# A change to a kernel

A Trainium2 kernel in raw Bass. Each change is traced through the code before it is run; then its result is given, and at the end why.

## The inputs

From the reference program:

~~~python
D_MODEL = 1024
BATCH = 1
SEQ = 256
DEPTH = 2
CTX_LEN = 256
GRID_W = 64
N_MOD = 9
D_FF = 2816
EPS = 1e-6
A_HEADS = 4
A_HEAD_DIM = 128
A_WIDTH = A_HEADS * A_HEAD_DIM
MLSTM_CHUNK = 128
CONV_W = 3
B_GROUPS = 4
B_GROUP_DIM = 128
B_WIDTH = B_GROUPS * B_GROUP_DIM
SGU_CHUNK = 128
EVEN_IN = 4 * A_WIDTH + 4 * A_HEADS + 2 * B_WIDTH
EVEN_MIX = A_WIDTH + B_WIDTH
C_HEADS = 16
C_KV_HEADS = 4
C_GROUP = C_HEADS // C_KV_HEADS
C_HEAD_DIM = 64
WINDOW = 128
ATTN_BLOCK = 128
ODD_QKV = (C_HEADS + 2 * C_KV_HEADS) * C_HEAD_DIM
ROPE_BASE = 10000.0
N_EVEN = (DEPTH + 1) // 2
N_ODD = DEPTH // 2
f32 = jnp.float32
DEPTH_2 = 1
N_ATTN_HEADS = 16
QK_NOPE_DIM = 64
QK_ROPE_DIM = 32
V_HEAD_DIM = 64
Q_LORA_RANK = 384
KV_LORA_RANK = 256
ROPE_THETA = 10000.0
Q_BLOCK = 128
ATTN_SCALE = (QK_NOPE_DIM + QK_ROPE_DIM) ** -0.5
N_SSD_HEADS = 16
SSD_HEAD_DIM = 64
SSD_GROUPS = 2
HEADS_PER_GROUP = N_SSD_HEADS // SSD_GROUPS
SSD_STATE = 128
SSD_CONV = 5
SSD_CHUNK = 128
FFN_CONV = 3
def setup_inputs(seed=0):
    out = dict(first_inputs(seed))
    for name, value in second_inputs(seed + 1).items():
        if name != "x":
            out[name + "_2"] = value
    return out
def setup_inputs(seed=0):
    import zlib
    import numpy as np
    out = dict(_drawn_inputs(seed))
    spreads = {}
    factors = {'mlstm_norm': 8.0,
     'sgu_norm': 6.77,
     'sgu_b': 3.428,
     'attn_sink': 25.867,
     'q_norm_2': 8.0,
     'ssd_conv_b_2': 5.676,
     'ssd_d_2': 7.098,
     'ffn_conv_b_2': 8.0}
    for name, (base, spread) in spreads.items():
        noise = np.random.default_rng([zlib.crc32(name.encode()), seed]).standard_normal(out[name].shape)
        drawn = base * np.exp(spread * noise) if base else spread * noise
        out[name] = __import__('jax').numpy.asarray(drawn.astype(out[name].dtype))
    for name, factor in factors.items():
        out[name] = (out[name] * factor).astype(out[name].dtype)
    return out
~~~

## The kernel

This version passes the check below. Parts that the changes do not touch are left out, as marked.

~~~python
from contextlib import ExitStack
import numpy as np
import concourse.bass as bass
from concourse import mybir
ALU = mybir.AluOpType
ACT = mybir.ActivationFunctionType
AX = mybir.AxisListType
F32 = mybir.dt.float32
F32R = mybir.dt.float32r
P = 128
D = 1024
KD = D // P
SEQ = 256
TOK = 2 * SEQ
TT = TOK // P
# ... lines 16 to 18 left out
KF = F // P
N_MOD = 9
N_MOD_2 = 6
HEADS = 4
HEAD = 128
W_A = HEADS * HEAD
GROUPS_B = 4
W_B = GROUPS_B * P
# ... lines 27 to 29 left out
ROPE_BASE = 10000.0
GRID_W = 64
# ... lines 32 to 39 left out
S_HEADS = 16
S_DIM = 64
S_GROUPS = 2
S_STATE = 128
S_PER = S_HEADS // S_GROUPS
D_INNER = S_HEADS * S_DIM
# ... lines 46 to 81 left out
    col = (np.arange(SEQ) % GRID_W).astype(np.float32)
    n_freq = C_DIM // 4
    inv = np.float32(ROPE_BASE) ** (-np.arange(n_freq, dtype=np.float32) / np.float32(n_freq))
# ... lines 85 to 91 left out
    inv = np.float32(ROPE_BASE) ** (-np.arange(0, axis, 2, dtype=np.float32) / np.float32(axis))
# ... lines 93 to 102 left out
class Line:
    def __init__(self, semaphore):
        self.semaphore, self.count, self.steps, self.passed = semaphore, 0, [], {}
    def wait(self, *marks):
        for m in marks:
# ... lines 108 to 112 left out
            if self.passed.get(id(m.semaphore), 0) < m.value:
                self.passed[id(m.semaphore)] = m.value
                self.steps.append((None, m.semaphore, m.value))
    def do(self, emit, *after, counted=True):
        self.wait(*after)
        if counted:
            self.count += 1
            self.steps.append((emit, self.semaphore, 1))
        else:
            self.steps.append((emit, None, 0))
        return Mark(self.semaphore, self.count)
    def load(self, out, in_, semaphore, value, *after):
        self.wait(*after)
        self.steps.append((lambda e: e.dma_start(out, in_), semaphore, 16))
        return Mark(semaphore, value)
    def last(self):
        return Mark(self.semaphore, self.count)
# ... lines 130 to 137 left out
class Buffers:
    def __init__(self, buffers):
        self.free = [(b, ()) for b in buffers]
    def take(self):
        return self.free.pop(0)
    def give(self, buffer, *marks):
        self.free.append((buffer, marks))
class Chunk:
    pass
class Program:
    def __init__(self, nc, dram, mem, sems, order):
        self.nc, self.dram, self.mem, self.sems = nc, dram, mem, sems
# ... lines 150 to 155 stand in the diff
        self.chunks = {}
        self.raw_free = [None] * RAW_SLOTS
        self.split_free = [None] * SPLIT_SLOTS
# ... lines 159 to 163 left out
    def tt(self, out, a, b, op, *after, line=None):
        return (line or self.DVE).do(lambda e: e.tensor_tensor(out, a, b, op), *after)
    def copy(self, out, a, *after):
        return self.DVE.do(lambda e: e.tensor_copy(out, a), *after)
    def ts(self, out, a, s1, s2, op0, op1, *after):
        if op1 is None:
            return self.DVE.do(lambda e: e.tensor_scalar(out, a, s1, None, op0), *after)
        return self.DVE.do(lambda e: e.tensor_scalar(out, a, s1, s2, op0, op1), *after)
    def stt(self, out, a, s, b, op0, op1, *after):
        return self.DVE.do(lambda e: e.scalar_tensor_tensor(out=out, in0=a, scalar=s, in1=b, op0=op0, op1=op1),
                           *after)
    def act(self, out, in_, func, *after, **kw):
        return self.ACT.do(lambda e: e.activation(out, in_, func, **kw), *after)
    def mm(self, out, lhs, rhs, start, stop, *after, counted=False):
        return self.PE.do(lambda e: e.matmul(out, lhs, rhs, start=start, stop=stop, skip_group_check=True),
                          *after, counted=counted)
    def turn(self, out, in_, *after, counted=False):
        ident = self.mat("ident")[0:in_.shape[0], 0:in_.shape[0]]
# ... lines 182 to 186 left out
        return self.mm(out, wl, xh, False, stop, counted=counted)
# ... lines 188 to 190 left out
    def vec(self, name, i=0, n=1):
        at = VECTORS[name][0] + i
        return self.mem["vectors"][:, at:at + n]
    def mat(self, name):
        at = MATRICES.index(name) * P
        return self.mem["matrices"][:, at:at + P]
    def barrier(self):
        marks = [x.last() for x in (self.PE, self.ACT, self.DVE, self.POOL) if x.count]
        for x in (self.PE, self.ACT, self.DVE, self.POOL, self.SP):
            x.wait(*marks)
        return marks
    def load_ahead(self):
        while self.loaded < len(self.order):
            i = self.loaded
            name, at, width, _ = self.order[i]
# ... lines 206 to 213 left out
            c.landed = self.SP.load(raw, self.dram[name][at, :, 0:width], self.sems["raw"][slot],
# ... lines 215 to 218 left out
        name, at, width, parts = self.order[i]
# ... lines 220 to 228 left out
        c.ready = self.split(c.hi, c.lo, c.raw, c.landed, self.split_free[s])
        self.raw_free[slot] = c.ready
    def next_chunk(self, name, at, width, parts=True):
# ... lines 232 to 265 left out
    def side_step(self, n=1):
        for _ in range(n):
            if not self.side:
                return
            name, k, sec, q, pair, dest, bias, _ = self.side.pop(0)
            chunk = self.next_chunk(name, k + sec * 4 + q, CHUNK, parts=False)
            w = chunk.raw.rearrange("p (k n) -> p k n", k=KD)
            bank, free = self.banks.take()
            for kt in range(KD):
                g = kt % 4
                m = self.mm(bank[32 * g:32 * g + 32, 0:256], self.mem["silu_c"][:, pair, kt, :], w[:, kt, :],
                            kt < 4, kt >= 4, chunk.ready, free, self.silu_c_ready, counted=kt == KD - 1)
            self.done_with(chunk, m)
            row, row_free = self.temps.take()
            m = self.act(row[:, 0:256], bank[:, 0:256], ACT.Copy, m, row_free)
            self.banks.give(bank, m)
            self.end_side()
            self.side_open = (row, m, dest, bias, sec * KD + 2 * q)
    side_open = None
    def end_side(self):
        if self.side_open is None:
            return
        row, ready, dest, bias, at = self.side_open
        self.side_open = None
        bank, free = self.banks.take()
        for j in range(2):
            m = self.mm(bank[:, 2 * j:2 * j + 2], row[:, j * P:(j + 1) * P], self.mat("sum_groups")[:, 0:2],
                        True, True, ready, free, counted=j == 1)
        self.temps.give(row, m)
        m = self.tt(dest[:, at:at + 2, :], bank[:, 0:4].rearrange("p (j s) -> p j s", j=2),
                    self.vec(bias[0], bias[1] + at, 2).unsqueeze(2).broadcast_to((P, 2, 2)), ALU.add, m)
        self.banks.give(bank, m)
    def section(self, dest, sec, op, value):
        view = dest[:, sec * KD:(sec + 1) * KD, :]
        return self.ts(view, view, value, None, op, None, self.DVE.last())
    def finish_side(self):
# ... lines 302 to 361 stand in the diff
    def project(self, name, at, ktiles, cols, n, sources, ready, finish, first=True, last=True,
                banks=None, tokens=False, col0=0):
        chunk = self.next_chunk(name, at, ktiles * cols)
# ... lines 365 to 367 left out
        for t in range(cols // P):
            bank, free = self.banks.take() if banks is None else banks[t]
            for k in range(ktiles):
                c = slice(t * P, (t + 1) * P)
                xh, xl = sources(k)
                m = self.mm3(bank[:, 0:n], (hi[:, k, c], lo[:, k, c]), (xh, xl), first and k == 0,
                             last and k == ktiles - 1, chunk.ready, free, ready[k] if ready else None,
                             counted=k == ktiles - 1)
            out.append((bank, m))
        self.done_with(chunk, m)
        if last:
# ... lines 379 to 381 left out
    def project_group(self, specs, n, sources, ready):
        opened = []
        for name, at, cols, finish in specs:
            chunk = self.next_chunk(name, at, KD * cols)
            parts = [x.rearrange("p (k n) -> p k n", k=KD) for x in (chunk.hi, chunk.lo)]
# ... lines 387 to 397 left out
        for _, _, banks, finish in opened:
            for t, (bank, m) in enumerate(banks):
                finish(t, bank, m)
    def project_tokens(self, name, at, ktiles, cols, tiles, sources, ready, finish, view=None):
# ... lines 402 to 404 left out
        for pair in range(len(tiles) // 2):
            bank, free = self.banks.take()
            for j in range(2):
                tt = tiles[2 * pair + j]
                for k in range(ktiles):
                    xh, xl = sources(k, tt)
                    m = self.mm3(bank[:, j * cols:(j + 1) * cols], (xh, xl), (hi[:, k, :], lo[:, k, :]), k == 0,
                                 k == ktiles - 1, chunk.ready, free, ready[k] if ready else None,
                                 counted=k == ktiles - 1)
            if pair == len(tiles) // 2 - 1:
                self.done_with(chunk, m)
            finish(pair, bank, m)
    def n_parts(self, k, n=TOK):
        return self.mem["n_hi"][:, k, 0:n], self.mem["n_lo"][:, k, 0:n]
    def add_gated(self, bank, m, k, gate, n, final=True):
        h = self.mem["h"]
        for s in range(n // SEQ):
            at = slice(s * SEQ, (s + 1) * SEQ)
            e = self.stt(h[:, k, at], bank[:, at], gate(k, s), h[:, k, at], ALU.mult, ALU.add, m)
        self.banks.give(bank, e)
        self.h_ready[k] = e
# ... lines 426 to 432 stand in the diff
        t, free = self.temps.take()
        m = self.act(t[:, 0:n], g_bank[:, 0:n], ACT.Silu, g_mark, free)
        self.banks.give(g_bank, m)
        m = self.tt(t[:, 0:n], t[:, 0:n], u_bank[:, 0:n], ALU.mult, m, u_mark)
        self.banks.give(u_bank, m)
        return t, m
    def hidden(self, w_in, w_out, n, ready, gate, finish):
        a_hi, a_lo = self.mem["a_hi"], self.mem["a_lo"]
# ... lines 441 to 447 stand in the diff
        def gated(j, found):
            t, m = gate(j, n, *found[0], *found[1])
            slot = self.a_next % A_SLOTS
# ... lines 451 to 454 left out
        def outward(half):
            tiles = list(range(half * (KF // 2), (half + 1) * (KF // 2)))
            parts = [tiles[0:6], tiles[6:11]]
            for q in range(D // 256):
                banks = None
                for i, part in enumerate(parts):
                    at = w_out[1] + (half * (D // 256) + q) * 2 + i
                    banks = self.project(w_out[0], at, len(part), 256, n,
# ... lines 463 to 465 left out
                                         first=i == 0, last=i == 1,
                                         banks=None if banks is None else [(b, mk) for b, mk in banks])
            for j in tiles:
                self.a_free[placed[j][0]] = self.PE.last()
        half = KF // 2
        found = [{}, {}]
        self.side_step()
# ... lines 473 to 479 left out
        for j in range(half + 1, KF):
            inward(j)
        outward(1)
# ... lines 483 to 491 stand in the diff
        sb = mem["stage"][:, 4 * P:8 * P].rearrange("c (g p) -> c g p", g=GROUPS_B)
        src = lambda k: self.n_parts(k)
        src_t = lambda k, tt: (mem["n_hi"][:, k, tt * P:(tt + 1) * P], mem["n_lo"][:, k, tt * P:(tt + 1) * P])
        def conv(base, out):
            def finish(t, bank, m):
                tile = base + t
                x, free = self.temps.take()
                xv = x[:, :].rearrange("p (s t) -> p s t", s=2)
                bv = bank[:, :].rearrange("p (s t) -> p s t", s=2)
                w = lambda tap: self.vec("conv", tap * 8 + tile)
                m = self.act(x[:, :], bank[:, :], ACT.Copy, m, free, scale=w(1))
                m = self.stt(xv[:, :, 1:SEQ], bv[:, :, 0:SEQ - 1], w(0), xv[:, :, 1:SEQ], ALU.mult, ALU.add, m)
                m = self.stt(xv[:, :, 0:SEQ - 1], bv[:, :, 1:SEQ], w(2), xv[:, :, 0:SEQ - 1], ALU.mult, ALU.add, m)
                self.banks.give(bank, m)
                m = self.act(out[:, tile % 4, :], x[:, :], ACT.Silu, m)
                self.temps.give(x, m)
            return finish
# ... lines 509 to 521 left out
        small = mem["small"]
        gates = small[:, 0:TT * 16].rearrange("p (t g) -> p t g", t=TT)
        gate_marks = []
        def store_gates(pair, bank, m):
            e = self.tt(gates[:, 2 * pair:2 * pair + 2, :], bank[:, 0:32].rearrange("p (t g) -> p t g", t=2),
                        self.vec("gate_b", 0, 16).unsqueeze(1).broadcast_to((P, 2, 16)), ALU.add, m)
            self.banks.give(bank, e)
            gate_marks.append(e)
# ... lines 530 to 538 left out
                self.banks.give(bank, m)
            self.project_tokens("even_in", 10 + c, KD, 256, range(TT), src_t, ready, store_vb)
        ss = small[:, 64:64 + TT]
        for tt in range(TT):
# ... lines 543 to 549 stand in the diff
        n_read = self.PE.last()
        for g in range(GROUPS_B):
            bank, free = self.banks.take()
            for tt in range(TT):
                m = self.mm(bank[:, tt * P:(tt + 1) * P], vb[:, tt, g * P:(g + 1) * P], ws_t[:, g, :], True, True,
                            m2, tables, free, counted=tt == TT - 1)
            t, free = self.temps.take()
            m = self.stt(t[:, :].rearrange("p (t c) -> p t c", t=TT), bank[:, :].rearrange("p (t c) -> p t c", t=TT),
                         self.vec("sgu", g), sb[:, g, :].unsqueeze(1).broadcast_to((P, TT, P)), ALU.mult, ALU.add,
                         m, free)
            self.banks.give(bank, m)
            m = self.tt(t[:, :], t[:, :], u_t[:, g, :], ALU.mult, m, self.ACT.last())
            m = self.split(mem["n_hi"][:, 4 + g, :], mem["n_lo"][:, 4 + g, :], t[:, :], m, n_read)
            self.temps.give(t, m)
            b_done.append(m)
        self.barrier()
        gv = gates.rearrange("p t (d w h) -> p t d w h", d=2, w=2)
        lf = small[:, 96:96 + 8 * TT].rearrange("p (t d h) -> p t d h", t=TT, d=2)
        e1 = small[:, 128:128 + 8 * TT].rearrange("p (t d h) -> p t d h", t=TT, d=2)
        c_col = small[:, 160:160 + 8 * TT].rearrange("p (t d h) -> p t d h", t=TT, d=2)
        for tt in range(TT):
            m = self.log_one_plus_exp(lf[:, tt], e1[:, tt], gv[:, tt, :, 1, :], -1.0, gate_marks,
                                      small[:, 192:200].rearrange("p (d h) -> p d h", d=2))
        m = self.ts(lf, lf, -1.0, None, ALU.mult, None, m)
        bank, free = self.banks.take()
        bv = bank[:, 0:8 * TT].rearrange("p (t d h) -> p t d h", t=TT, d=2)
        for tt in range(TT):
            for d in range(2):
                tri = self.mat(("tri_f", "tri_b")[d])
                m2 = self.mm(bv[:, tt, d, :], tri, lf[:, tt, d, :], True, True, m, free, counted=True)
        m = self.tt(c_col, gv[:, :, :, 0, :], bv, ALU.subtract, m2)
        self.banks.give(bank, m)
# ... lines 582 to 592 stand in the diff
        for c in range(4):
            self.project("even_out", c, KD, 256, n, src, [m] * KD,
                         lambda t, bank, mk, c=c: self.add_gated(bank, mk, 2 * c + t, self.mod_scale(dest, 5), n))
        self.barrier()
    def log_one_plus_exp(self, out, e1, x, sign, after, tmp):
        m = self.ts(tmp, x, -1.0, None, ALU.mult, None, *after, self.DVE.last())
        m = self.tt(e1, tmp, x, ALU.min, m)
        m = self.act(e1, e1, ACT.Exp, m)
        m = self.ts(tmp, e1, 1.0, None, ALU.add, None, m)
        ln = self.act(out, tmp, ACT.Ln, m)
        m = self.stt(e1, tmp, 1.0, e1, ALU.subtract, ALU.subtract, m)
        r = self.DVE.do(lambda e: e.reciprocal(tmp, tmp), m, ln)
        m = self.tt(e1, e1, tmp, ALU.mult, r)
        m = self.tt(out, out, e1, ALU.subtract, m, ln)
        m = self.ts(tmp, x, sign, 0.0, ALU.mult, ALU.max, m)
        return self.tt(out, out, tmp, ALU.add, m)
    def mlstm(self, q_t, k_t, v, lf, c_col, m_cols):
        mem, small = self.mem, self.mem["small"]
        h_sum = mem["e_vb"]
        scale = HEAD ** -0.5
# ... lines 613 to 616 left out
        wide = lambda ap: ap.rearrange("p (h t) -> p h t", h=HEADS)
        ones = self.mat("ones")
# ... lines 619 to 622 left out
        for step in range(TT):
            for d in range(2):
# ... lines 625 to 630 left out
                for h in range(HEADS):
# ... lines 632 to 634 left out
                    mc = self.mm(c_bank[:, at], c_col[:, tt, d, h:h + 1].broadcast_to((P, P)), self.mat("ident"),
                                 True, True, c_free, m_cols, counted=h == HEADS - 1)
# ... lines 637 to 746 left out
        x, free = self.temps.take()
# ... lines 748 to 751 left out
        bank, free = self.banks.take()
# ... lines 753 to 759 left out
    def softmax(self, bank, m, scale, sink, out, out_free):
        slot = self.soft_n % 8
        self.soft_n += 1
        small, at = self.mem["small"], 8 * slot
        top, total = small[:, at:at + 1], small[:, at + 1:at + 2]
# ... lines 765 to 767 left out
        else:
            m = self.ts(top, top, -scale, sink[1], ALU.mult, ALU.min, m)
        p, free = self.temps.take()
        m = self.act(p[:, :], bank[:, :], ACT.Exp, m, free, scale=scale, bias=top, accum_out=total)
        self.banks.give(bank, m)
        if sink is not None:
            extra = small[:, at + 2:at + 3]
            m = self.act(extra, sink[0], ACT.Exp, m, bias=top)
            m = self.tt(total, total, extra, ALU.add, m)
        m = self.DVE.do(lambda e: e.reciprocal(total, total), m)
        m = self.ts(p[:, :], p[:, :], total, None, ALU.mult, None, m)
        self.soft_free[slot] = m
        t_bank, free = self.banks.take()
        for k in range(TT):
            m2 = self.turn(t_bank[:, k * P:(k + 1) * P], p[:, k * P:(k + 1) * P], m, free, counted=k == TT - 1)
        self.temps.give(p, m2)
        m = self.act(out, t_bank[:, :].rearrange("p (k q) -> p k q", k=TT), ACT.Copy, m2, out_free)
        self.banks.give(t_bank, m)
# ... lines 786 to 794 stand in the diff
        near = mem["stage"][:, 2 * SEQ:4 * SEQ].rearrange("q (b k) -> q b k", b=X_TILES)
        src_t = lambda k, tt: (mem["n_hi"][:, k, tt * P:(tt + 1) * P], mem["n_lo"][:, k, tt * P:(tt + 1) * P])
        swap = self.mat("swap")
        def store_k(t, bank, m):
            e = self.act(k_t[:, t, SEQ:TOK], bank[:, SEQ:TOK], ACT.Copy, m)
            self.rope(k_t[:, t, 0:SEQ], bank, e, P, cos, sin, swap, tables)
        self.project("odd_kv", 0, KD, 256, TOK, lambda k: self.n_parts(k), ready, store_k)
# ... lines 802 to 808 left out
        n_read = self.PE.last()
        neg = mem["small"][:, 128:144]
# ... lines 811 to 815 left out
        ready = [None] * KD
        for kv in range(C_KV):
            low = (kv % 2) * C_DIM
            rows = slice(low, low + C_DIM)
            for qb in range(X_TILES):
# ... lines 821 to 841 left out
                tiles = slice((kv // 2) * 4, (kv // 2) * 4 + 4)
                at = slice(qb * P, (qb + 1) * P)
                m = self.split(mem["n_hi"][rows, tiles, at], mem["n_lo"][rows, tiles, at],
                               t[rows, :].rearrange("p (j q) -> p j q", j=4), m, n_read)
                self.temps.give(t, m)
        for c in range(4):
            self.project("odd_out", c, KD, 256, SEQ, lambda k: self.n_parts(k, SEQ), [m] * KD,
                         lambda t, bank, mk, c=c: self.add_gated(bank, mk, 2 * c + t, self.mod_scale(dest, 5), SEQ))
        self.barrier()
    def second_mixer(self, dest):
        mem, small = self.mem, self.mem["small"]
# ... lines 853 to 861 stand in the diff
        src_x = lambda k: self.n_parts(k, SEQ)
        src_t = lambda k, tt: (mem["n_hi"][:, k, tt * P:(tt + 1) * P], mem["n_lo"][:, k, tt * P:(tt + 1) * P])
# ... lines 864 to 880 stand in the diff
            self.project("in_q", c, KD, (256, P)[c], SEQ, src_x, ready, lambda t, bank, m: found.append((bank, m)))
        m_cq = latent(found, SEQ, "q_norm", Q_RANK, cq)
        found = []
        self.project("in_kv", 0, KD, 256, TOK, src, ready, lambda t, bank, m: found.append((bank, m)))
        m_ckv = latent(found, TOK, "kv_norm", KV_RANK, ckv)
        def store_kr(t, bank, m):
# ... lines 887 to 890 left out
            self.m_kr = self.rope_from(kr[0:QD, 0:SEQ], x, e, QD, cos, sin, self.mat("turn"), tables)
        self.project("in_kr", 0, KD, P, TOK, src, ready, store_kr)
        def store_z(c):
            def finish(t, bank, m):
                self.banks.give(bank, self.act(z_t[:, 2 * c + t, :], bank[:, 0:SEQ], ACT.Silu, m))
            return finish
        for c in range(4):
            self.project("in_z", c, KD, 256, SEQ, src_x, ready, store_z(c))
        def conv(base, n):
            def finish(t, bank, m):
                tile = base + t
                s = n // SEQ
                x, free = self.temps.take()
                xv = x[:, 0:n].rearrange("p (s t) -> p s t", s=s)
                bv = bank[:, 0:n].rearrange("p (s t) -> p s t", s=s)
                w = lambda tap: self.vec("sconv_w", tap * 12 + tile)
                m = self.act(x[:, 0:n], bank[:, 0:n], ACT.Identity, m, free, scale=w(2),
                             bias=self.vec("sconv_b", tile))
                for tap in (0, 1, 3, 4):
                    off = tap - 2
                    o = slice(max(0, -off), SEQ - max(0, off))
                    i = slice(max(0, off), SEQ - max(0, -off))
                    m = self.stt(xv[:, :, o], bv[:, :, i], w(tap), xv[:, :, o], ALU.mult, ALU.add, m)
                self.banks.give(bank, m)
                out = xs_t[:, tile, 0:n] if tile < 8 else b_t[:, tile - 8, 0:n] if tile < 10 else c_t[:, tile - 10, :]
                m = self.act(out, x[:, 0:n], ACT.Silu, m)
                self.temps.give(x, m)
# ... lines 918 to 932 left out
        mix = mem["m_mix"]
        parts = lambda k: (mem["y_hi"][:, k, :], mem["y_lo"][:, k, :])
        for q in range(4):
            banks = None
            for i in range(2):
                banks = self.project("mix_out", 2 * q + i, KD, 256, SEQ, lambda k, i=i: parts(8 * i + k), None,
                                     lambda t, bank, m, q=q: self.banks.give(
                                         bank, self.act(mix[:, 2 * q + t, :], bank[:, 0:SEQ], ACT.Copy, m)),
                                     first=i == 0, last=i == 1, banks=banks)
        self.post_norm(mix, dest, 2, "mix_post")
    def post_norm(self, mix, dest, sec, weight, last=False):
# ... lines 944 to 960 stand in the diff
        xs, bt, y, state = mem["s_xs"], mem["s_b"], mem["s_y"], mem["s_state"]
        cb = mem["s_cb"]
        at = 64 + 32 * TT
        da = small[:, at:at + 32 * TT].rearrange("p (t g) -> p t g", t=TT)
        col = small[:, at + 128:at + 256].rearrange("p (t g) -> p t g", t=TT)
        e1 = small[:, at + 256:at + 288]
        tmp = small[:, at + 288:at + 320]
        neg_a = small[:, at + 320:at + 352]
        m = None
        for tt in range(TT):
            m = self.log_one_plus_exp(da[:, tt, :], e1, dt[:, tt, :], 1.0, [m], tmp)
        m = self.DVE.do(lambda e: e.tensor_copy(dt, da), m)
        m2 = self.act(neg_a, self.vec("a_log", 0, 32), ACT.Exp)
        m2 = self.ts(neg_a, neg_a, -1.0, None, ALU.mult, None, m2)
        m_da = self.tt(da, dt, neg_a.unsqueeze(1).broadcast_to((P, TT, 32)), ALU.mult, m, m2)
        bank, free = self.banks.take()
        for tt in range(TT):
            for d in range(2):
                g = slice(tt * 32 + d * 16, tt * 32 + d * 16 + 16)
                m = self.mm(bank[:, g], self.mat(("tri_f", "tri_b")[d]), da[:, tt, d * 16:d * 16 + 16], True, True,
                            m_da, free, counted=tt == TT - 1 and d == 1)
        m_col = self.ts(col, bank[:, 0:32 * TT].rearrange("p (t g) -> p t g", t=TT), -1.0, None, ALU.mult, None, m)
        self.banks.give(bank, m_col)
        for tt in range(TT):
            for half in range(2):
                bank, free = self.banks.take()
                for j in range(4):
                    m = self.turn(bank[:, j * P:(j + 1) * P], xs_t[:, 4 * half + j, tt * P:(tt + 1) * P], free,
                                  counted=j == 3)
# ... lines 990 to 996 left out
        bank, free = self.banks.take()
        for tt in range(X_TILES):
            for g in range(S_GROUPS):
                o = (tt * S_GROUPS + g) * P
                m = self.mm(bank[:, o:o + P], b_t[:, g, tt * P:(tt + 1) * P], c_t[:, g, tt * P:(tt + 1) * P], True,
                            True, free, counted=True)
# ... lines 1003 to 1006 left out
        wide = lambda ap: ap.rearrange("p (h l) -> p h l", h=4)
# ... lines 1008 to 1010 left out
        for d in range(2):
# ... lines 1012 to 1014 left out
            for step, tt in enumerate(order):
# ... lines 1016 to 1023 left out
                if tt < X_TILES:
                    cols = slice(tt * P, (tt + 1) * P)
                    for quad in range(4):
# ... lines 1027 to 1049 left out
                        for j in range(4):
# ... lines 1051 to 1054 left out
                            m = self.mm(out, state[:, h * S_DIM:(h + 1) * S_DIM], ce[:, j * P:(j + 1) * P], False,
                                        True, m_state, m3, counted=j == 3)
# ... lines 1057 to 1076 left out
                for g in range(S_GROUPS):
                    m = self.tt(heads(xd[g][:, :]), heads(xd[g][:, :]),
                                w[:, g * S_PER:(g + 1) * S_PER].unsqueeze(2).broadcast_to((P, S_PER, S_DIM)),
                                ALU.mult, m1, m_xd, self.PE.last())
                    bank, free = self.banks.take()
                    gc = slice(g * 512, (g + 1) * 512)
                    m4 = self.mm(bank[:, :], bt[:, tt, g * P:(g + 1) * P], xd[g][:, :], True, True, m, free,
                                 counted=True)
                    if step == 0:
                        m5 = self.copy(state[:, gc], bank[:, :], m4)
                    else:
                        sv = state[:, gc].rearrange("p (h e) -> p h e", h=S_PER)
                        m5 = self.tt(sv, sv, fade[:, g * S_PER:(g + 1) * S_PER].unsqueeze(2).broadcast_to(
                            (P, S_PER, S_DIM)), ALU.mult, m4, m2, self.DVE.last())
                        m5 = self.tt(state[:, gc], state[:, gc], bank[:, :], ALU.add, m5)
                    self.banks.give(bank, m5)
                    self.temps.give(xd[g], m4)
                m_state = m5
        for k in range(KD):
# ... lines 1096 to 1112 stand in the diff
        n = 0
        free_g = None
        for g in range(M_HEADS // HEADS_AT_ONCE):
# ... lines 1116 to 1119 left out
            for h in range(HEADS_AT_ONCE):
                bank, free = self.banks.take()
                for k in range(3):
                    m = self.mm3(bank[0:QD, 0:SEQ], (hi[:, k, h, :], lo[:, k, h, :]),
                                 (cq[0][:, k, :], cq[1][:, k, :]), k == 0, k == 2, chunk.ready, free, counted=k == 2)
# ... lines 1125 to 1142 left out
            for pair in range(2):
                bank, free = self.banks.take()
                for j in range(2):
                    tt = 2 * pair + j
                    c = slice(tt * P, (tt + 1) * P)
                    for k in range(2):
                        m = self.mm3(bank[:, j * 256:(j + 1) * 256].rearrange("p (h c) -> p h c", h=HEADS_AT_ONCE),
                                     (ckv[0][:, k, c], ckv[1][:, k, c]),
                                     (hi[:, k, :, NOPE:P], lo[:, k, :, NOPE:P]), k == 0, k == 1, free,
                                     counted=k == 1)
# ... lines 1153 to 1156 left out
            for h in range(HEADS_AT_ONCE):
# ... lines 1158 to 1165 left out
                rows = slice((h % 2) * V_DIM, (h % 2) * V_DIM + V_DIM)
                out, free = self.banks.take()
                for k in range(TT):
                    m = self.mm(out[rows, 0:SEQ], v_g[:, k, h * V_DIM:(h + 1) * V_DIM], buf[:, k, :], k == 0,
                                k == TT - 1, done, v_ready, free, counted=k == TT - 1)
# ... lines 1171 to 1177 left out
                self.temps.give(t, m)
            free_g = self.PE.last()
    def second_ffn(self, dest):
# ... lines 1181 to 1187 stand in the diff
            w = lambda tap: self.vec("fconv_w", tap * KF + j)
            m = self.act(t[:, 0:n], g_bank[:, 0:n], ACT.Identity, g_mark, free, scale=w(1),
                         bias=self.vec("fconv_b", j))
            m = self.stt(t[:, 1:n], g_bank[:, 0:n - 1], w(0), t[:, 1:n], ALU.mult, ALU.add, m)
            m = self.stt(t[:, 0:n - 1], g_bank[:, 1:n], w(2), t[:, 0:n - 1], ALU.mult, ALU.add, m)
# ... lines 1193 to 1198 left out
        def finish(k, bank, m, final):
            if k in seen:
                e = self.tt(acc[:, k, :], acc[:, k, :], bank[:, 0:SEQ], ALU.add, m, self.DVE.last())
            else:
                e = self.copy(acc[:, k, :], bank[:, 0:SEQ], m)
            seen.add(k)
            self.banks.give(bank, e)
        self.hidden(("up", 0), ("down", 0), SEQ, ready, gate, finish)
        self.post_norm(acc, dest, 5, "ffn_post", last=True)
    def compose(self):
        mem, dram, sems = self.mem, self.dram, self.sems
# ... lines 1210 to 1212 left out
        h_in = [self.SP.load(mem["h"][:, :, :], dram["tokens"], sems["h"], 16)]
# ... lines 1214 to 1216 left out
        self.DVE.wait(zero)
# ... lines 1218 to 1230 left out
        self.h_ready = [h_in[0]] * KD
        self.squares = []
        for k in range(KD):
            self.add_square(k, TOK)
        def scales(dest, ones_, halves):
            for s in ones_:
                self.section(dest, s, ALU.add, 1.0)
            for s in halves:
                self.section(dest, s, ALU.mult, half)
        self.ffn_with_gate("ffn_in", 0, "ffn_out", 0, mods[0], (0, 1, 2), TOK)
        self.finish_side()
        scales(mods[0], [4, 7], [8])
        self.even_mixer(mods[0])
        self.modulation("ada", 36, 0, mods[1], ("ada_b", N_MOD * KD), [1, 0, 2, 3, 4, 5, 6, 7, 8])
        self.ffn(("ffn_in", KF), ("ffn_out", 16), mods[0], (6, 7, 8), TOK)
        self.finish_side()
        scales(mods[1], [1, 4, 7], [2, 8])
        self.modulation("mod_2", 0, 1, mod_2, ("b_mod", 0), [0, 1, 2, 3, 4, 5])
        self.ffn(("ffn_in", 2 * KF), ("ffn_out", 32), mods[1], (0, 1, 2), TOK)
        self.odd_mixer(mods[1])
# ... lines 1251 to 1266 stand in the diff
        self.second_ffn(mod_2)
# ... lines 1268 to 1274 stand in the diff
                state["halved"] = True
                self.section(dest, secs[2], ALU.mult, 0.5)
                self.DVE.wait(self.DVE.last())
            self.add_gated(bank, m, k, self.mod_scale(dest, secs[2]), n, final)
        self.hidden((w_in, i), (w_out, o), n, ready, self.silu_gate, finish)
def build(nc, dram):
    base = [16512]
    mem = {}
    def place(name, shape, dtype=F32, at=None):
        width = 4
        for s in shape[1:]:
            width *= s
        offset = base[0] if at is None else at
        t = nc.alloc_sbuf_tensor_at(name, shape, dtype, offset=offset)
        if at is None:
            base[0] += (width + 31) // 32 * 32
        return t
    mem["h"] = place("h", [P, KD, TOK])
    n_at = base[0]
    mem["n_hi"] = place("n_hi", [P, KD, TOK], F32R)
    mem["n_lo"] = place("n_lo", [P, KD, TOK], F32R)
    a_at = base[0]
    mem["a_hi"] = place("a_hi", [P, A_SLOTS, TOK], F32R)
    mem["a_lo"] = place("a_lo", [P, A_SLOTS, TOK], F32R)
# ... lines 1299 to 1301 left out
    mem["temps"] = [place(f"temp{i}", [P, TOK]) for i in range(TEMPS)]
    mem["matrices"] = place("matrices", [P, len(MATRICES) * P])
    mem["vectors"] = place("vectors", [P, N_VECTORS])
    mem["stage"] = place("stage", [P, 8 * P])
# ... lines 1306 to 1312 stand in the diff
    K = 1024
    for i, x in enumerate(("e_q", "e_k", "e_v", "e_o", "e_u", "e_vb")):
        mem[x] = place(x, [P, 4, TOK], at=a_at + i * 8 * K)
    mem["e_c0"] = place("e_c0", [P, HEADS, HEAD], at=n_at)
    mem["e_c1"] = place("e_c1", [P, HEADS, HEAD], at=n_at + 2 * K)
    mem["e_extra"] = [place(f"e_extra{i}", [P, TOK], at=n_at + 16 * K + i * 2 * K) for i in range(4)]
    mem["o_q"] = place("o_q", [P, KD, SEQ], at=a_at)
    mem["o_k"] = place("o_k", [P, 2, TOK], at=a_at + 8 * K)
# ... lines 1321 to 1324 left out
    mem["m_ckh"] = place("m_ckh", [P, 2, TOK], F32R, at=a_at + 6 * K)
    mem["m_ckl"] = place("m_ckl", [P, 2, TOK], F32R, at=a_at + 10 * K)
    mem["m_kr"] = place("m_kr", [P, TOK], at=a_at + 14 * K)
# ... lines 1328 to 1345 left out
    mem["banks"] = [nc.alloc_psum_tensor(f"bank{i}", [P, 512], F32) for i in range(8)]
    with ExitStack() as stack:
        def semaphore(name):
            return stack.enter_context(nc.semaphore(name))
        sems = {x: semaphore(f"s_{x}") for x in ("pe", "act", "dve", "sp", "pool", "matrices", "vectors", "h",
                                                 "stage", "out")}
        sems["raw"] = [semaphore(f"s_raw{i}") for i in range(RAW_SLOTS)]
        first = Program(nc, dram, mem, sems, None)
        first.compose()
        program = Program(nc, dram, mem, sems, first.asked)
# ... lines 1356 to 1359 left out
        def _(engine):
            program.SP.run(engine)
        @block.tensor
        def _(engine):
# ... lines 1364 to 1370 left out
def chunks(w, cols, width=None):
# ... lines 1372 to 1389 left out
def kernel(**inputs):
# ... lines 1391 to 1446 left out
    dram = {k: nc.dram_tensor(k, v.shape, F32, kind="ExternalInput").ap() for k, v in arrays.items()}
    dram["out"] = nc.dram_tensor("out", (P, KD, SEQ), F32, kind="ExternalOutput").ap()
# ... lines 1449 to 1451 left out
~~~

## The check

Each version is built for the chip and then run in the instruction-level simulator with its race detector on. The run must end, and the outputs must be finite and agree with the reference within bounds. A version can fail by a data race, a semaphore race, a deadlock, NaN or inf, wrong values, a read of memory that it has not written, or a refusal by the build. The simulator fills memory that was never written with NaN and refuses most reads of bytes that still belong to an earlier tile.

## Change 1, to the kernel above

~~~diff
--- before.py
+++ after.py
@@ -150,6 +150,7 @@
         self.PE, self.ACT, self.DVE, self.SP, self.POOL = (Line(sems[n]) for n in ("pe", "act", "dve", "sp", "pool"))
         self.banks = Buffers(mem["banks"])
         self.temps = Buffers(mem["temps"])
+        self.columns = Buffers(mem["columns"])
         self.order = order
         self.asked = []
         self.loaded = self.prepared = self.finished = 0
@@ -302,60 +303,81 @@
         while self.side:
             self.side_step()
         self.end_side()
-    def square_sum(self, tiles, n, *after):
+    def sum_columns(self, bank, at, squares, tokens, first, last, *after):
+        for tt in range(tokens // P):
+            m = self.mm(bank[:, at + tt:at + tt + 1], squares[:, tt * P:(tt + 1) * P],
+                        self.mat("ones")[0:squares.shape[0], 0:1], first and tt == 0, last, *after,
+                        counted=tt == tokens // P - 1)
+        return m
+    def rstd(self, bank, tiles, width, *after):
+        col, free = self.columns.take()
+        inv = col[:, 0:tiles]
+        m = self.act(inv, bank[:, 0:tiles], ACT.Sqrt, *after, free, scale=1.0 / width, bias=self.mem["eps"][:, 0:1])
+        self.banks.give(bank, m)
+        m = self.DVE.do(lambda e: e.reciprocal(inv, inv), m)
+        wide, free = self.banks.take()
+        m = self.spread(wide, inv, tiles, m, free)
+        self.columns.give(col, m)
+        return wide, m
+    def spread(self, bank, columns, tiles, *after):
+        for tt in range(tiles):
+            m = self.mm(bank[:, tt * P:(tt + 1) * P], columns[:, tt:tt + 1].broadcast_to((P, P)),
+                        self.mat("ident"), True, True, *after, counted=tt == tiles - 1)
+        return m
+    def norm_of(self, tiles, n, width, *after):
         bank, free = self.banks.take()
         for i, t in enumerate(tiles):
             sq, sq_free = self.temps.take()
             m = self.act(sq[0:t.shape[0], 0:n], t, ACT.Square, sq_free, *after)
-            m = self.mm(bank[:, 0:n], self.mat("ones")[0:t.shape[0], :], sq[0:t.shape[0], 0:n], i == 0,
-                        i == len(tiles) - 1, m, free, counted=True)
+            m = self.sum_columns(bank, 0, sq[0:t.shape[0], 0:n], n, i == 0, i == len(tiles) - 1, m, free)
             self.temps.give(sq, m)
-        return bank, m
-    def rstd(self, out, total, width, *after):
-        eps = self.mem["eps"][0:out.shape[0], 0:1]
-        m = self.act(out, total, ACT.Sqrt, *after, scale=1.0 / width, bias=eps)
-        return self.DVE.do(lambda e: e.reciprocal(out, out), m)
+        return self.rstd(bank, n // P, width, m)
+    def load_root_table(self):
+        self.act(self.mem["eps"][:, 1:2], self.mem["eps"][:, 0:1], ACT.Sqrt, self.ACT.last())
     def add_square(self, k, n):
         if not self.squares:
             self.square_bank, self.square_free = self.banks.take()
             self.square_count = 0
+            self.load_root_table()
         sq, free = self.temps.take()
         m = self.act(sq[:, 0:n], self.mem["h"][:, k, 0:n], ACT.Square, free, self.h_ready[k])
         self.squares.append((sq, m, n))
-        if len(self.squares) > 2 and self.square_count < len(self.squares) - 2:
+        if self.square_count < len(self.squares) - 2:
             self.sum_square()
     def sum_square(self):
         sq, m, n = self.squares[self.square_count]
         first, last = self.square_count == 0, self.square_count == KD - 1
-        m = self.mm(self.square_bank[:, 0:n], self.mat("ones"), sq[:, 0:n], first, last, m, self.square_free,
-                    counted=True)
+        m = self.sum_columns(self.square_bank, 0, sq[:, 0:n], n, first, last, m, self.square_free)
         self.temps.give(sq, m)
         self.square_count += 1
         return m
-    def h_square_sum(self, n):
+    def h_rstd(self, n):
         while self.square_count < KD:
             m = self.sum_square()
         self.squares = []
-        return self.square_bank, m
+        return self.rstd(self.square_bank, n // P, D, m)
     squares = ()
     def norm(self, scale, shift, n, *after):
         h, n_hi, n_lo = self.mem["h"], self.mem["n_hi"], self.mem["n_lo"]
-        bank, m = self.h_square_sum(n)
-        inv, free = self.temps.take()
-        m = self.rstd(inv[:, 0:n], bank[:, 0:n], D, m, free)
-        self.banks.give(bank, m)
-        ready = []
-        for k in range(KD):
-            t, free = self.temps.take()
-            for s in range(n // SEQ):
-                at = slice(s * SEQ, (s + 1) * SEQ)
-                a = self.stt(t[:, at], h[:, k, at], scale(k, s), inv[:, at], ALU.mult, ALU.mult, m, free, after)
+        inv, m = self.h_rstd(n)
+        ready, scaled = [], []
+        parts = [(s, slice(s * SEQ, (s + 1) * SEQ)) for s in range(n // SEQ)]
+        def finish():
+            k, t, marks = scaled.pop(0)
+            for (s, at), a in zip(parts, marks):
                 b = self.act(n_hi[:, k, at], t[:, at], ACT.Identity, a, bias=shift(k, s))
                 c = self.stt(n_lo[:, k, at], t[:, at], shift(k, s), n_hi[:, k, at].bitcast(F32), ALU.add,
                              ALU.subtract, b)
             self.temps.give(t, c)
             ready.append(c)
-        self.temps.give(inv, c)
+        for k in range(KD):
+            t, free = self.temps.take()
+            scaled.append((k, t, [self.stt(t[:, at], h[:, k, at], scale(k, s), inv[:, at], ALU.mult, ALU.mult, m,
+                                           free, after) for s, at in parts]))
+            if k:
+                finish()
+        finish()
+        self.banks.give(inv, self.DVE.last())
         return ready
     def mod_scale(self, dest, sec):
         return lambda k, s: dest[:, sec * KD + k, s:s + 1]
@@ -426,7 +448,7 @@
         if final:
             self.add_square(k, n)
     def ffn(self, w_in, w_out, dest, secs, n):
-        ready = self.norm(self.mod_scale(dest, secs[1]), self.mod_scale(dest, secs[0]), n, self.h_ready)
+        ready = self.norm(self.mod_scale(dest, secs[1]), self.mod_scale(dest, secs[0]), n)
         self.hidden(w_in, w_out, n, ready, self.silu_gate,
                     lambda k, bank, m, final: self.add_gated(bank, m, k, self.mod_scale(dest, secs[2]), n, final))
     def silu_gate(self, j, n, g_bank, g_mark, u_bank, u_mark):
@@ -441,7 +463,7 @@
         placed = {}
         def inward(j):
             found = {}
-            self.side_step()
+            self.side_step(2)
             self.project(w_in[0], w_in[1] + j, KD, 2 * P, n, lambda k: self.n_parts(k, n), ready,
                          lambda t, bank, m: found.__setitem__(t, (bank, m)))
             gated(j, found)
@@ -483,9 +505,8 @@
     def even_mixer(self, dest):
         mem = self.mem
         n = TOK
-        ready = self.norm(self.mod_scale(dest, 4), self.mod_scale(dest, 3), n, self.h_ready)
-        self.finish_side()
         self.barrier()
+        ready = self.norm(self.mod_scale(dest, 4), self.mod_scale(dest, 3), n)
         q_t, k_t, v, o_t, u_t, vb = (mem[x] for x in ("e_q", "e_k", "e_v", "e_o", "e_u", "e_vb"))
         tables = self.SP.load(mem["stage"][:, :], self.dram["even_tables"], self.sems["stage"], 16)
         ws_t = mem["stage"][:, 0:4 * P].rearrange("q (g p) -> q g p", g=GROUPS_B)
@@ -543,7 +564,8 @@
             sq, free = self.temps.take()
             m = self.act(sq[:, :], vb[:, tt, :], ACT.Square, free, self.ACT.last(), accum_out=ss[:, tt:tt + 1])
             self.temps.give(sq, m)
-        m = self.rstd(ss, ss, W_B, m)
+        m = self.act(ss, ss, ACT.Sqrt, m, scale=1.0 / W_B, bias=mem["eps"][:, 0:1])
+        m = self.DVE.do(lambda e: e.reciprocal(ss, ss), m)
         for tt in range(TT):
             m2 = self.ts(vb[:, tt, :], vb[:, tt, :], ss[:, tt:tt + 1], None, ALU.mult, None, m)
         b_done = []
@@ -582,11 +604,10 @@
         self.mlstm(q_t, k_t, v, lf, c_col, m)
         h_sum = mem["e_vb"][:, :, :]
         for h in range(HEADS):
-            bank, m = self.square_sum([h_sum[:, h, :]], n, self.DVE.last())
+            bank, m = self.norm_of([h_sum[:, h, :]], n, HEAD, self.DVE.last())
             inv, free = self.temps.take()
-            m = self.rstd(inv[:, :], bank[:, :], HEAD, m, free)
+            m = self.tt(inv[:, :], bank[:, :], h_sum[:, h, :], ALU.mult, m, free)
             self.banks.give(bank, m)
-            m = self.tt(inv[:, :], inv[:, :], h_sum[:, h, :], ALU.mult, m)
             m = self.stt(inv[:, :], inv[:, :], self.vec("mnorm", h), o_t[:, h, :], ALU.mult, ALU.mult, m)
             m = self.split(mem["n_hi"][:, h, :], mem["n_lo"][:, h, :], inv[:, :], m, self.PE.last())
             self.temps.give(inv, m)
@@ -786,9 +807,8 @@
         return m
     def odd_mixer(self, dest):
         mem = self.mem
-        ready = self.norm(self.mod_scale(dest, 4), self.mod_scale(dest, 3), TOK, self.h_ready)
-        self.finish_side()
         self.barrier()
+        ready = self.norm(self.mod_scale(dest, 4), self.mod_scale(dest, 3), TOK)
         q_t, k_t, v = mem["o_q"], mem["o_k"], mem["o_v"]
         tables = self.SP.load(mem["stage"][:, :], self.dram["odd_tables"], self.sems["stage"], 32)
         cos, sin = mem["stage"][:, 0:SEQ], mem["stage"][:, SEQ:2 * SEQ]
@@ -853,9 +873,8 @@
         wsc = small[:, 0:2 * KD].rearrange("p (k s) -> p k s", k=KD)
         m = self.tt(wsc, dest[:, KD:2 * KD, :], self.vec("mix_pre", 0, KD).unsqueeze(2).broadcast_to((P, KD, 2)),
                     ALU.mult, self.DVE.last())
-        ready = self.norm(lambda k, s: wsc[:, k, s:s + 1], self.mod_scale(dest, 0), TOK, self.h_ready, m)
-        self.finish_side()
         self.barrier()
+        ready = self.norm(lambda k, s: wsc[:, k, s:s + 1], self.mod_scale(dest, 0), TOK, m)
         tables = self.SP.load(mem["stage"][:, 0:2 * SEQ], self.dram["mla_tables"], self.sems["stage"], 48)
         cos, sin = mem["stage"][:, 0:SEQ], mem["stage"][:, SEQ:2 * SEQ]
         src = lambda k: self.n_parts(k)
@@ -864,17 +883,15 @@
         cq, ckv, kr = (mem["m_cqh"], mem["m_cql"]), (mem["m_ckh"], mem["m_ckl"]), mem["m_kr"]
         z_t, xs_t, b_t, c_t = mem["m_z"], mem["m_xs"], mem["m_b"], mem["m_c"]
         def latent(banks, n, weight, width, parts):
-            total, m = self.square_sum([b[:, 0:n] for b, _ in banks], n, [mk for _, mk in banks])
-            inv, free = self.temps.take()
-            m = self.rstd(inv[:, 0:n], total[:, 0:n], width, m, free)
-            self.banks.give(total, m)
+            inv, m = self.norm_of([b[:, 0:n] for b, _ in banks], n, width, [mk for _, mk in banks])
             for k, (bank, _) in enumerate(banks):
                 t, free = self.temps.take()
-                e = self.stt(t[:, 0:n], bank[:, 0:n], self.vec(weight, k), inv[:, 0:n], ALU.mult, ALU.mult, m, free)
+                e = self.ts(t[:, 0:n], bank[:, 0:n], self.vec(weight, k), None, ALU.mult, None, free)
                 self.banks.give(bank, e)
+                e = self.tt(t[:, 0:n], t[:, 0:n], inv[:, 0:n], ALU.mult, m, e)
                 e = self.split(parts[0][:, k, 0:n], parts[1][:, k, 0:n], t[:, 0:n], e)
                 self.temps.give(t, e)
-            self.temps.give(inv, e)
+            self.banks.give(inv, e)
             return e
         found = []
         for c in range(2):
@@ -944,17 +961,14 @@
         small = self.mem["small"]
         gw = small[:, 0:KD]
         m0 = self.tt(gw, dest[:, sec * KD:(sec + 1) * KD, 0], self.vec(weight, 0, KD), ALU.mult, self.DVE.last())
-        bank, m = self.square_sum([mix[:, k, :] for k in range(KD)], SEQ, self.ACT.last(), self.DVE.last())
-        inv, free = self.temps.take()
-        m = self.rstd(inv[:, 0:SEQ], bank[:, 0:SEQ], D, m, free)
-        self.banks.give(bank, m)
+        inv, m = self.norm_of([mix[:, k, :] for k in range(KD)], SEQ, D, self.ACT.last(), self.DVE.last())
         h = self.mem["h"]
         for k in range(KD):
             e = self.stt(mix[:, k, :], mix[:, k, :], gw[:, k:k + 1], inv[:, 0:SEQ], ALU.mult, ALU.mult, m, m0)
             self.h_ready[k] = self.tt(h[:, k, 0:SEQ], h[:, k, 0:SEQ], mix[:, k, :], ALU.add, e)
             if not last:
                 self.add_square(k, SEQ)
-        self.temps.give(inv, e)
+        self.banks.give(inv, e)
     def ssd(self, dt):
         mem, small = self.mem, self.mem["small"]
         xs_t, b_t, c_t, z_t = mem["m_xs"], mem["m_b"], mem["m_c"], mem["m_z"]
@@ -1096,17 +1110,14 @@
             m = self.stt(y[:, k, :], xs_t[:, k, 0:SEQ], self.vec("ssd_d", k), y[:, k, :], ALU.mult, ALU.add,
                          self.DVE.last())
             m = self.tt(y[:, k, :], y[:, k, :], z_t[:, k, :], ALU.mult, m)
-        bank, m = self.square_sum([y[:, k, :] for k in range(KD)], SEQ, m)
-        inv, free = self.temps.take()
-        m = self.rstd(inv[:, 0:SEQ], bank[:, 0:SEQ], D_INNER, m, free)
-        self.banks.give(bank, m)
+        inv, m = self.norm_of([y[:, k, :] for k in range(KD)], SEQ, D_INNER, m)
         for k in range(KD):
             t, free = self.temps.take()
             e = self.stt(t[:, 0:SEQ], y[:, k, :], self.vec("ssd_norm", k), inv[:, 0:SEQ], ALU.mult, ALU.mult, m,
                          free, self.PE.last())
             e = self.split(mem["y_hi"][:, 8 + k, :], mem["y_lo"][:, 8 + k, :], t[:, 0:SEQ], e)
             self.temps.give(t, e)
-        self.temps.give(inv, e)
+        self.banks.give(inv, e)
     def latent_attention(self, cq, ckv, kr, cos, sin):
         mem = self.mem
         p_free = [None, None]
@@ -1181,7 +1192,7 @@
         mem, small = self.mem, self.mem["small"]
         wsc = small[:, 16:16 + KD]
         m = self.tt(wsc, dest[:, 4 * KD:5 * KD, 0], self.vec("ffn_pre", 0, KD), ALU.mult, self.DVE.last())
-        ready = self.norm(lambda k, s: wsc[:, k:k + 1], self.mod_scale(dest, 3), SEQ, self.h_ready, m)
+        ready = self.norm(lambda k, s: wsc[:, k:k + 1], self.mod_scale(dest, 3), SEQ, m)
         acc = mem["f_out"]
         def gate(j, n, g_bank, g_mark, u_bank, u_mark):
             t, free = self.temps.take()
@@ -1251,16 +1262,13 @@
         scales(mod_2, [1, 4], [])
         self.ffn(("ffn_in", 3 * KF), ("ffn_out", 48), mods[1], (6, 7, 8), SEQ)
         h = mem["h"]
-        bank, m = self.h_square_sum(SEQ)
-        inv, free = self.temps.take()
-        m = self.rstd(inv[:, 0:SEQ], bank[:, 0:SEQ], D, m, free)
-        self.banks.give(bank, m)
+        inv, m = self.h_rstd(SEQ)
         ctx_in = self.SP.load(h[:, :, SEQ:TOK], dram["ctx_2"], sems["h"], 32, self.barrier())
         for k in range(KD):
             e = self.stt(h[:, k, 0:SEQ], h[:, k, 0:SEQ], self.vec("final", k), inv[:, 0:SEQ], ALU.mult, ALU.mult, m)
             self.h_ready[k] = [e, ctx_in]
             self.add_square(k, TOK)
-        self.temps.give(inv, e)
+        self.banks.give(inv, e)
         self.barrier()
         self.second_mixer(mod_2)
         self.barrier()
@@ -1268,7 +1276,7 @@
         out = self.SP.load(dram["out"], h[:, :, 0:SEQ], sems["out"], 16, self.h_ready)
         self.SP.wait(out)
     def ffn_with_gate(self, w_in, i, w_out, o, dest, secs, n):
-        ready = self.norm(self.mod_scale(dest, secs[1]), self.mod_scale(dest, secs[0]), n, self.h_ready)
+        ready = self.norm(self.mod_scale(dest, secs[1]), self.mod_scale(dest, secs[0]), n)
         state = {"halved": False}
         def finish(k, bank, m, final):
             if not state["halved"]:
@@ -1306,7 +1314,8 @@
     mem["mods"] = [place(f"mod{i}", [P, N_MOD * KD, 2]) for i in range(2)]
     mem["mod_2"] = place("mod_2", [P, N_MOD_2 * KD, 2])
     mem["silu_c"] = place("silu_c", [P, 2, KD, 32])
-    mem["small"] = place("small", [P, 768])
+    mem["small"] = place("small", [P, 640])
+    mem["columns"] = [place(f"column{i}", [P, 8]) for i in range(4)]
     mem["zeros"] = place("zeros", [P, 8])
     mem["eps"] = place("eps", [P, 8])
     assert base[0] <= 229368, base[0]
~~~

### Trace

1. The diff, in order.
   - `Program.__init__`: adds `self.columns`, a pool over the new `mem["columns"]`.
   - `square_sum` is replaced by `sum_columns`, `spread` and `norm_of`. Sums go to PSUM columns 0 to tiles-1, and the result is a PSUM bank `wide`.
   - `add_square`, `sum_square`, `h_rstd`: same change. `load_root_table` writes `eps[:, 1:2]`.
   - `norm`: software-pipelined, `inv` in PSUM, `h_ready` dropped from its waits.
   - `hidden`: `side_step(2)` per `inward`.
   - `even_mixer`, `odd_mixer`, `second_mixer`: `finish_side()` removed, barrier moved before the norm.
   - RMS of `vb`: inlined.
   - Head norm, `latent`, `post_norm`, `ssd`, final norm: take `inv` from a bank.
   - `small` shrinks from 768 to 640, and four `[P, 8]` columns are placed.

2. `sum_columns`, n=512, eight tiles. At i=0, tt=0 `start` is True; tt=1..3 have start False; at i=1..7 all are False. Does the one start spoil columns 1 to 3? The Trainium skill's PSUM page says a first matmul clears the written-bits of the whole 2 KiB bank, and a later one without the flag overwrites where the bit is clear. So tt=1..3 overwrite at i=0 and everything adds from i=1 on. The output is [128,1]: stationary `squares[:, 128 tokens]`, moving `ones[0:K, 0:1]`. It gives one token sum per partition.

3. `rstd`: ACT Sqrt reads `bank[:, 0:4]` after the counted last matmul and writes a column. DVE takes the reciprocal after that. `spread` waits on the reciprocal and on the bank's `free`, and writes out[m, n] = inv[n] into columns tt*128. Each has start True, and nothing accumulates across slices. The column returns with the PE mark. `eps[:, 0:1]` is read, and only `eps[:, 1:2]` is newly written, on ACT alone.

4. PSUM operands: `stt(t, h, scale, inv)` has one PSUM tensor. `tt(inv, bank, h_sum)` has one. `latent` now does `ts` from the project bank and then `tt` with `inv`, one PSUM tensor each. That respects the limit of one PSUM tensor input on VectorE.

5. Does `latent`'s `ts`, which waits only on `free`, race the project matmuls or the ACT Square? DVE earlier issued the reciprocal, which waited on the Sqrt, which waited on the PE sums, which waited on every Square, and the Squares waited on `mk`. The wait on the DVE queue precedes `ts`, so both are ordered.

6. Bank returns: `norm` gives `inv` with `DVE.last()`. `post_norm` and the final norm give the last `stt`. `latent` and `ssd` give the split that waits on the last DVE read. DVE marks are cumulative, so all reads are covered. Banks held at once: `latent` has three plus the sum bank, then three plus `wide`; `post_norm` has `wide` plus the square bank. Eight suffice.

7. `norm` without `h_ready`: `add_square` waits on `self.h_ready[k]` in ACT, `ctx_in` included. The sums wait on those squares, and `m` of `spread` follows. DVE reads of `h` after `m` are ordered. Temps: two live, as `inv` plus `t` were before.

8. Barrier before the norm: earlier users of the n and a regions are finished by it. The norm does not touch `stage`, and later consumers wait on `ready`.

9. `small` 640: `ssd` uses at = 64+128 = 192, its printed slices ending at 192+352 = 544. The largest printed index fits. Space changes by -512+128 bytes, a shrink.

10. Removed `finish_side()`. It did two things: it drained `self.side`, and it called `end_side()`, which performs the summing matmuls and the `tt` into `dest[:, at:at + 2, :]` for the open item. `side_step` ends an item only when a following item is popped: `self.end_side()` then `self.side_open = (row, m, dest, bias, ...)`. With an empty list it does `if not self.side: return`, without `end_side`. So the last item queued needs a `finish_side`.

11. Who supplies it for each batch? For `mods[0]`, `self.finish_side()` follows `ffn_with_gate`. For `ada` into `mods[1]`, `self.finish_side()` follows the `(6, 7, 8)` ffn, before `scales(mods[1], ...)`. For `mod_2`: `self.modulation("mod_2", ...)`, `self.ffn(("ffn_in", 2 * KF), ...)`, `self.odd_mixer(mods[1])`, `scales(mod_2, [1, 4], [])`. No `finish_side` is printed here. Before the change `odd_mixer` contained it.

12. Count for `mod_2`: six sections. The item address is `sec * KD + 2 * q` with `k + sec * 4 + q`, so q = 0..3, two columns each, 24 items. The ffn calls `side_step()` once. The printed loop `range(half + 1, KF)` is j = 12..21, ten calls of two; further calls lie in 473 to 479, which are left out. If those run about ten inwards, 21 items go there and the remaining three at j = 12 and 13. Either way, leftovers are popped by the `3 * KF` ffn. The 24th item, section 5, q = 3, at = 46, stays in `side_open`.

13. Could anything end it later? After the inward loop comes `outward(1)`, and `even_mixer`'s def follows. The printed parts of `project`, `second_mixer`, `second_ffn` and `compose` have no `end_side`. `second_mixer` lost its own call in the same diff. The left-out gaps sit inside other helpers, and the call's printed homes are gone.

14. Consequence: `mod_2[:, 46:48, :]` gets no write. `second_ffn` ends in `self.post_norm(acc, dest, 5, "ffn_post", last=True)`, whose first line reads `dest[:, 40:48, 0]` into `gw`. Columns k = 6 and 7 of `gw` come from bytes nothing wrote. The simulator's fill there is NaN. It goes through `stt` into `mix[:, 6]` and `mix[:, 7]`, then `h[:, 6:8, 0:SEQ]`, which is stored to `out`. An initial memset of `mod_2` in left-out lines would turn this into wrong values instead, but none is printed.

15. Weighing: the column sums, PSUM reuse and dropped waits all close. The unfinished last modulation item is met on every schedule and reaches the output through the final gate. The forecast is a failure by NaN; a reported read of unwritten memory is the nearest alternative.

Verdict before the run: it produces NaN or inf (chance of passing: 7 in 100).

### Result

The version read memory that it had not written, or went out of bounds.

~~~text
RuntimeError: Attempt to read data for sbuf tensor mod_2_75 (id: 32) accessed memory that's partially uninitialized
~~~

## Trying a fix

Steps 10 to 14 found this: the message's `mod_2_75` is `mod_2`, whose columns 46 and 47 `post_norm` reads for section 5. Repair must supply the missing `end_side`; `finish_side()` after the `2 * KF` ffn does so before `scales`, as `mods[0]` and `mods[1]` have it.

~~~diff
--- before.py
+++ after.py
@@ -1259,4 +1259,5 @@
         self.modulation("mod_2", 0, 1, mod_2, ("b_mod", 0), [0, 1, 2, 3, 4, 5])
         self.ffn(("ffn_in", 2 * KF), ("ffn_out", 32), mods[1], (0, 1, 2), TOK)
+        self.finish_side()
         self.odd_mixer(mods[1])
         scales(mod_2, [1, 4], [])
~~~

The call drains any items left and ends the open one, so all 48 columns of `mod_2` are written on DVE before `scales`. It needs one bank and returns the held row; the calls before `scales(mods[0], ...)` and `scales(mods[1], ...)` stand in the same state, with squares pending. No space is added. The fault showed likely at the last gate, near the run's end, so little can hide behind it; a late race or value error remains possible. Chance of passing: 88 in 100.

The patched version passed the check.

The pass confirms that the added `finish_side()` supplies the missing write; the patched version was not run on a chip. It cures the fault by restoring one of the three removed drains, a little earlier than `odd_mixer` had it. The forecast's "likely at the last gate" is not settled, since the message names no instruction. No other printed batch lacks its drain.

## Why change 1 failed

The rule that decides is the check's own: a version can fail by a read of memory that it has not written. Before the change, `self.finish_side()` in `odd_mixer` closed the item ahead of `scales(mod_2, [1, 4], [])`, and the call in `second_mixer` came later still. A chip would be harmed too, by the code: two of eight gate columns would hold leftover bytes and scale the output (not run).

The trace in hindsight. The trace's cause was right, but the manner of failure was not: NaN was predicted, and a refused read came. Steps 10 to 12 decided it.

Step 14 is false where it says the fill "goes through `stt`" and is "stored to `out`": the run stopped at the read. Step 15 repeats this with "The forecast is a failure by NaN", though it names the refused read as the nearest alternative.

The result settles step 14's doubt about a memset: none covered all the bytes read. Step 12's "about ten inwards" was a guess at left-out lines. The count of 24 items, and section 5 with q = 3 as the last, rest on `modulation`, whose body is left out. Step 13 is false where it says the gaps "sit inside other helpers": lines 887 to 890 and 918 to 932 lie in `second_mixer` itself, which it had just named. Its conclusion that nothing ends the item later is borne out by the refused read and the pass with one added call. The patched version keeps the rest of the change, the other two removed calls included.

To carry over. When a flush call is removed from a deferred-work queue, check for each batch that something still closes the last item before its destination is read, because an emptied list does not mean the open item was written.
